# Transformer block with attention, SSD mixer and product-key expert feed-forward layer

A Trainium2 kernel in Tile, and a series of changes to it. Each change is traced through the code, then its result is given.

`main` traces both 512-token halves through attention, the SSD mixer, normalisation and the product-key `scores`, while `drive` interleaves two background streams through `step`: `urgent`, which routes tiles, and `side`, a queue that runs `modulation_rest` first and then gathers expert rows. Routing keeps 16 experts for each of 8 heads per token; tiles below `few[hb]` in a half go to `gathered`, and the others go to `spread`, which writes a gate table `g_d` to DRAM. `dense` then runs all experts in 128 groups for the `g_d` tiles, multiplying each group's activations by gates loaded into `gl` and accumulating in six PSUM banks. The single `gate` bank is shared by `gathered`, `routing` and `spread` under the `claimed` flag. Dependencies between accesses follow the order in which the code issues them, so `await_gates` drives the routing until `missing` is empty before `dense` loads gates.

## The inputs

The reference program's inputs, by name, type and shape:

~~~text
x: float32 [1, 1024, 1024]
c: float32 [1, 1024]
w_ada: float32 [1, 1024, 6144]
b_ada: float32 [1, 6144]
w_in: float32 [1, 1024, 10272]
conv_w: float32 [1, 4, 3072]
conv_b: float32 [1, 3072]
dt_bias: float32 [1, 32]
a_log: float32 [1, 32]
d_skip: float32 [1, 32]
ssd_norm_w: float32 [1, 2048]
lambda_q1: float32 [1, 64]
lambda_k1: float32 [1, 64]
lambda_q2: float32 [1, 64]
lambda_k2: float32 [1, 64]
da_subln_w: float32 [1, 128]
w_attn_branch: float32 [1, 1024, 1024]
w_ssd_branch: float32 [1, 2048, 1024]
w_out: float32 [1, 1024, 1024]
ln1_g: float32 [1, 1024]
ln1_b: float32 [1, 1024]
peer_w_query: float32 [1, 1024, 2048]
peer_sub_keys: float32 [1, 2, 128, 128]
peer_u: float32 [1, 16384, 1024]
peer_v: float32 [1, 16384, 1024]
ln2_g: float32 [1, 1024]
ln2_b: float32 [1, 1024]
~~~

## The kernel

This version passes the check below. Parts that the changes do not touch are left out, as marked.

~~~python
import math
from collections import deque
from contextlib import ExitStack
from itertools import chain, islice
from types import SimpleNamespace
import concourse.bass as bass
import concourse.tile as tile
from concourse import mybir
from concourse.masks import make_identity
F32 = mybir.dt.float32
F32R = mybir.dt.float32r
I32 = mybir.dt.int32
BF16 = mybir.dt.bfloat16
U32 = mybir.dt.uint32
AF = mybir.ActivationFunctionType
ALU = mybir.AluOpType
AX = mybir.AxisListType
P = 128
D = 1024
T = 1024
TH = 512
KD = 8
HEADS = 8
GROUPS = 4
NSEL = 128
NCAND = 50
OWN = 16
ALPHA = 2.0 ** 0.25
EPS = 1e-5
LAMBDA_INIT = 0.8 - 0.6 * math.exp(0.0)
BIG = 1.0e30
ROW_LEN = [16 // (i + 1) for i in range(8)]
ROW_OFF = [sum(ROW_LEN[:i]) for i in range(8)]
def bcast_rows(ap, offset, n, parts=P):
    return bass.AP(tensor=ap.tensor, offset=ap.offset + offset, ap=[[0, parts], [1, n]])
PACED = mybir.EngineType.DVE, mybir.EngineType.SP
class Block:
    n_two = 12
    n_four = 5
    n_row = 6
    n_row2 = 7
    lead = 12
    ahead = 1000000
    ratio = 0.55
    ratio1 = 0.8
    lag = 6, 2
    behind_by = 2
    rows_by = 4
    few = 2, 3
    banks = {"pj0": 1, "pj1": 1, "ms": 2, "S": 3, "gate": 1}
    def __init__(self, ctx, tc, a, out):
        self.tc, self.nc, self.a, self.out = tc, tc.nc, a, out
        self.ctx = ctx
    def setup(self):
        nc, tc, a, ctx = self.nc, self.tc, self.a, self.ctx
        self.dr = ctx.enter_context(tc.tile_pool(name="dr", bufs=1, space=bass.MemoryType.DRAM))
        self.ps = ctx.enter_context(tc.tile_pool(name="ps", bufs=2, space=bass.MemoryType.PSUM))
        cp, dr = self.cp, self.dr
        self.silu_c()
        self.ident = cp.tile([P, P], F32, name="ident")
        make_identity(nc, self.ident)
        self.ones = cp.tile([P, 1], F32, name="ones")
        nc.vector.memset(self.ones, 1.0)
        self.sel_last = cp.tile([P, P], F32, name="sel_last")
# ... lines 65 to 69 left out
        self.dist = cp.tile([P, T], F32, name="dist")
        nc.gpsimd.iota(
            self.dist, pattern=[[-1, T]], base=896, channel_multiplier=1,
            allow_small_or_imprecise_dtypes=True,
        )
        nc.gpsimd.affine_select(
# ... lines 76 to 78 left out
        self.tri = cp.tile([P, 384], F32, name="tri")
# ... lines 80 to 85 left out
        self.iota_c = cp.tile([P, P], F32, name="iota_c")
        nc.gpsimd.iota(
            self.iota_c, pattern=[[1, P]], base=0, channel_multiplier=0,
            allow_small_or_imprecise_dtypes=True,
        )
        self.own = []
        for i in range(2):
            self.own.append(cp.tile([P, 4, 31 + OWN], F32, name=f"own{i}"))
            nc.gpsimd.memset(self.own[i], 0.0)
        self.mod_d = dr.tile([24, P], F32, name="mod_d")
        self.cum_d = dr.tile([2, 32, TH], F32, name="cum_d")
        self.kT_d = dr.tile([HEADS, P, TH], F32, name="kT_d")
        self.v_d = dr.tile([HEADS, P, 4, P], F32, name="v_d")
        self.state_d = dr.tile([GROUPS, P, 512], F32, name="state_d")
        self.m_d = dr.tile([2, P, KD, TH], F32, name="m_d")
        self.b_d = dr.tile([2, P, KD, TH], F32, name="b_d")
        self.x1_d = dr.tile([T, D], F32, name="x1_d")
        self.h2_d = dr.tile([T, D], F32, name="h2_d")
        self.sc_d = dr.tile([8, P, 16, P], F32, name="sc_d")
        self.y_d = dr.tile([8, P, D], F32, name="y_d")
        self.h2s_d = [dr.tile([P, KD, TH - P * self.few[0]], F32R, name=f"h2s_d{i}") for i in range(2)]
        self.g_d = {
            hb * 4 + t: dr.tile([P, 16, P, 8], F32, name=f"g_d{hb * 4 + t}")
            for hb in range(2) for t in range(self.few[hb], 4)
        }
    def parameters(self):
        nc, a, cp = self.nc, self.a, self.cp
        def put(dst, src):
            i = nc.sync.dma_start(dst, src)
            self.behind(i.ins, self.after[i.ins.engine])
        def load(name, shape, src):
            t = cp.tile(shape, F32, name=name)
            put(t, src)
            return t
        conv_w = load("conv_w", [P, 24, 4], a["conv_w"])
        conv_b = load("conv_b", [P, 24], a["conv_b"])
        self.ln1 = load("ln1", [P, 2, KD], a["ln1"])
        self.norm_w = load("norm_w", [P, 16], a["norm_w"])
        subln = load("subln", [P, 1], a["subln"])
        dt_bias = load("dt_bias", [32, 1], a["dt_bias"])
        a_log = load("a_log", [32, 1], a["a_log"])
        self.dt_bias = dt_bias
        self.keysT = load("keysT", [P, 2, P], a["keysT"])
        self.conv_w, self.conv_b = conv_w, conv_b
        nc.vector.tensor_scalar_mul(conv_w, conv_w, 0.5)
        nc.vector.tensor_scalar_mul(conv_b, conv_b, 0.5)
        self.subln = cp.tile([P, 1], F32, name="sublns")
        nc.vector.tensor_scalar_mul(self.subln, subln, 1.0 - LAMBDA_INIT)
        self.dskip = cp.tile([P, 16], F32, name="dskip")
        ds = a["d_skip"]
        for hf in range(2):
            put(
                self.dskip[hf * 64 : hf * 64 + 64, :],
                bass.AP(tensor=ds.tensor, offset=ds.offset + hf, ap=[[0, 64], [2, 16]]),
            )
        self.neg_a = cp.tile([32, 1], F32, name="neg_a")
        nc.scalar.activation(self.neg_a, a_log, AF.Exp)
        nc.vector.tensor_scalar_mul(self.neg_a, self.neg_a, -1.0)
        lq = self.gp.tile([P, 4, 64], F32, name="lq", tag="val")
        for i in range(4):
            put(lq[:, i, :], bcast_rows(a["lambdas"], i * 64, 64))
        lp = self.gp.tile([P, 2, 64], F32, name="lp", tag="top")
        nc.vector.tensor_tensor(lp, lq[:, 0:2, :], lq[:, 2:4, :], op=ALU.mult)
        ls = cp.tile([P, 2], F32, name="ls")
        nc.vector.tensor_reduce(ls, lp, axis=AX.X, op=ALU.add)
        nc.scalar.activation(ls, ls, AF.Exp)
        self.neg_lam = cp.tile([P, 1], F32, name="neg_lam")
        nc.vector.scalar_tensor_tensor(
            self.neg_lam, ls[:, 1:2], -LAMBDA_INIT, ls[:, 0:1], op0=ALU.add, op1=ALU.subtract
        )
        self.halo = cp.tile([P, 24, 3], F32, name="halo")
        nc.vector.memset(self.halo, 0.0)
    def psum(self, name, tag=None):
        if tag is None:
            self.turn ^= 1
            tag = f"pj{self.turn}"
        return self.ps.tile([P, 512], F32, name=name, tag=tag, bufs=self.banks[tag])
    def two(self, name, shape=(P, 512), dtype=F32):
        return self.mp.tile(list(shape), dtype, name=name, tag="two", bufs=self.n_two)
    def four(self, name, shape=(P, 1024), dtype=F32):
        return self.mp.tile(list(shape), dtype, name=name, tag="four", bufs=self.n_four)
    def wsplit(self, src, kk=KD, scale=None, cols=P, after=None):
        nc, wp = self.nc, self.wp
        raw = wp.tile([P, kk, P], F32, name="wraw", tag="wraw", bufs=3)
        hi = wp.tile([P, kk, P], F32R, name="whi", tag="whi", bufs=2)
        lo = wp.tile([P, kk, P], F32R, name="wlo", tag="wlo", bufs=2)
        if cols < P:
            nc.vector.memset(raw, 0.0)
        nc.sync.dma_start(raw[:, :, :cols], src)
        if scale is None:
            nc.scalar.copy(hi, raw)
            i = nc.vector.tensor_tensor(lo, raw, hi.bitcast(F32), op=ALU.subtract)
        else:
            nc.scalar.activation(hi, raw, AF.Copy, scale=scale)
            i = nc.vector.scalar_tensor_tensor(
                lo, raw, scale, hi.bitcast(F32), op0=ALU.mult, op1=ALU.subtract
            )
        if after:
            self.behind(i.ins, after)
        return hi, lo
    def rsqrt(self, x, pool, name):
        nc = self.nc
        y, t = [pool.tile(list(x.shape), F32, name=name + c, tag=name + c, bufs=2) for c in "yt"]
# ... lines 189 to 196 left out
    def split(self, hi, lo, src):
        nc = self.nc
        nc.scalar.copy(hi, src)
        nc.vector.tensor_tensor(lo, src, hi.bitcast(F32), op=ALU.subtract)
    def proj(self, w, r, name, kk=KD, ps=None):
        ps = self.psum(name) if ps is None else ps
        self.projs([w], r, [ps], kk)
        return ps
    def parts(self, w, r, name):
        ps = self.psum(name)
        for k in (0, 3, 6):
            self.projs([w], r, [ps], ks=range(k, min(k + 3, KD)))
            if k < 6:
                yield 1.9
        return ps
    def projs(self, ws, r, pss, kk=KD, ks=None):
        first = True
        for k in ks or range(kk):
# ... lines 215 to 224 left out
    def behind(self, ins, name):
        self.tc.add_manual_dep(
            ins, name,
            mybir.DependencyInfo(mybir.DependencyClass.NoSync, mybir.DependencyReason.DATA),
            reason="order",
        )
    def turned(self, ps, src, inline=False):
        for tt in range(4):
            sl = slice(tt * P, tt * P + P)
            i = self.nc.tensor.transpose(ps[:, sl], src[:, sl], self.ident)
            if inline:
                self.behind(i.ins, self.last)
                self.last = i.ins.name
        return ps
    def silu_c(self):
        nc = self.nc
        self.b_col = self.cp.tile([P, 48], F32, name="b_col")
        self.acc = self.cp.tile([P, 48, 2], F32, name="mod_acc")
        self.mod = self.cp.tile([P, 48], F32, name="mod")
# ... lines 244 to 250 left out
        for i, tag in enumerate(("cand", "ci")):
            self.cs.append(self.gp.tile([P, 512], F32, name="cs", tag=tag, bufs=1))
# ... lines 253 to 268 left out
    def modulation_rest(self):
# ... lines 270 to 278 left out
        m = self.cp.tile([P, 24], F32, name="mod2")
# ... lines 280 to 284 left out
    def row(self, name):
        if self.dp and name == "grow":
            return self.dp.tile([P, D], F32, name=name, tag="row2", bufs=self.n_row2)
        return self.gp.tile([P, D], F32, name=name, tag="row", bufs=self.n_row)
    def hidden(self, hb):
        nc, a = self.nc, self.a
        hi = self.hp.tile([P, KD, TH], F32R, name="hhi", tag="hhi")
        lo = self.hp.tile([P, KD, TH], F32R, name="hlo", tag="hlo")
        for k in range(KD):
            x, h = self.two("xT"), self.two("hT")
            loads = [nc.sync.dma_start(x, a["xT"][k * P : k * P + P, hb * TH : hb * TH + TH])]
            if not hb:
                loads += [self.modulation(k), self.modulation(8 + k)]
                for i in loads:
                    if self.after:
                        self.behind(i.ins, self.after[i.ins.engine])
                    self.after = {i.ins.engine: i.ins.name}
            nc.scalar.activation(
                h, x, AF.Identity, scale=self.mod[:, 8 + k : 9 + k], bias=self.mod[:, k : k + 1]
            )
            if hb:
                nc.vector.tensor_copy(hi[:, k, :], h)
            else:
                nc.scalar.copy(hi[:, k, :], h)
            eng = nc.vector if hb else nc.gpsimd
            eng.tensor_tensor(lo[:, k, :], h, hi[:, k, :].bitcast(F32), op=ALU.subtract)
        return hi, lo
# ... lines 312 to 339 left out
    def head(self, hb, h, big, qkv):
# ... lines 341 to 346 left out
        hd.ms = self.mp.tile([P, 4], F32, name="att_m", tag="att_m", bufs=2)
        return hd
    def att_scores(self, u, j):
# ... lines 350 to 352 left out
        if j == 0:
            u.e, u.st = [], self.mp.tile([P, 10], F32, name="att_s", tag="att_s", bufs=6)
# ... lines 355 to 393 left out
    def att_values(self, u):
# ... lines 395 to 400 left out
        sq = self.mp.tile([P, P], F32, name="att_q", tag="att_q", bufs=2)
# ... lines 402 to 405 left out
    def att_norm(self, hd):
        nc, ms, on = self.nc, hd.ms, hd.on
        nc.vector.tensor_scalar(ms, ms, 1.0 / P, EPS, op0=ALU.mult, op1=ALU.add)
        rs = self.rsqrt(ms, self.mp, "att")
        nc.vector.tensor_tensor(on, on, rs.unsqueeze(2).to_broadcast([P, 4, P]), op=ALU.mult)
    def att_out(self, hd):
        ps = self.psum("ps_oT", tag="ms")
        for qt in range(4):
            self.nc.tensor.transpose(ps[:, qt * P : qt * P + P], hd.on[:, qt, :], self.ident)
        self.split(*hd.big, ps)
    def attention(self, hb, hT, heads, big, start):
        fill, prev, done = iter(()), None, None
        def more(n=1):
            for x in islice(fill, n):
                yield x
# ... lines 421 to 458 left out
    def bigs(self, n):
        return [
            [self.bp.tile([P, TH], F32R, name=x, tag=x, bufs=b) for x, b in (("bighi", 8), ("biglo", 9))]
            for _ in range(n)
        ]
    def held(self, tag):
        return self.bp.tile([P, TH], F32, name="held", tag=tag, bufs=8 if tag == "bighi" else 9)
    def join(self, big):
        return _Cat(big, 0), _Cat(big, 1)
    def attn_out(self, hb, hT, big):
        nc, a = self.nc, self.a
        for oc in range(KD):
            th = self.gate_of(64 + oc, hT)
            ps = self.proj(self.wsplit(a["w_attn"][oc], scale=self.subln), self.join(big), "ps_b")
            nc.vector.scalar_tensor_tensor(th, th, 1.0, ps, op0=ALU.add, op1=ALU.mult)
            nc.scalar.dma_start(self.m_d[hb, :, oc, :], th)
            yield 10.5
    def gate_of(self, blk, hT):
        ps = self.proj(self.wsplit(self.a["w_in"][blk]), hT, "ps_g")
        th = self.two("th")
        self.nc.scalar.activation(th, ps, AF.Tanh, scale=0.5)
        return th
# ... lines 481 to 506 left out
    def ssd_decays(self, hb, x, cum):
# ... lines 508 to 516 left out
        tok = mp.tile([P, 2, 4, 32], F32, name="dt_tok", tag="dt_tok")
# ... lines 518 to 524 left out
        ends = mp.tile([P, 2, 32], F32, name="ends", tag="ends")
        nc.vector.tensor_copy(ends.rearrange("p a b -> p (a b)"), ps[:, :64])
        dec = mp.tile([P, 4, 32], F32, name="dec", tag="dec")
# ... lines 528 to 533 left out
    def ssd_start(self, hb, hT, out):
        x, cum = yield from self.ssd_dt(hb, hT)
        yield 1.4
        bT = yield from self.conv(hb, 16, hT)
        yield 1.4
        out.append(self.ssd_decays(hb, x, cum))
        out += [bT, (yield from self.conv(hb, 20, hT))]
        yield 1.4
    def conv(self, hb, blk, hT):
        nc, a = self.nc, self.a
        ps = yield from self.parts(self.wsplit(a["w_in"][40 + blk]), hT, "ps_x")
        raw = self.mp.tile([P, TH + 3], F32, name="raw", tag="raw", bufs=2)
# ... lines 546 to 656 left out
    def gate_z(self, blk, hT, th):
        nc = self.nc
        ps = self.proj(self.wsplit(self.a["w_in"][24 + blk]), hT, "ps_z")
        nc.scalar.activation(th, ps, AF.Tanh, scale=0.5)
        nc.vector.scalar_tensor_tensor(th, th, 1.0, ps, op0=ALU.add, op1=ALU.mult)
    def ssd_gate(self, blk, xT, yp, y, zz):
        nc = self.nc
        nc.vector.scalar_tensor_tensor(
            y, xT, self.dskip[:, blk : blk + 1], yp, op0=ALU.mult, op1=ALU.add
        )
        nc.vector.scalar_tensor_tensor(y, y, 0.5, zz, op0=ALU.mult, op1=ALU.mult)
        nc.scalar.activation(zz, y, AF.Square)
# ... lines 669 to 676 left out
    def ssd(self, hb, hT, dts, bc, xT):
        big = []
        for g in range(GROUPS):
# ... lines 680 to 685 left out
            ssq = self.mp.tile([P, 4, 4], F32, name="ssq", tag="ssq", bufs=2)
# ... lines 687 to 716 left out
    def ssd_norm(self, g, ys, ssq):
        nc, mp = self.nc, self.mp
        r = mp.tile([P, 4], F32, name="ssd_r", tag="ssd_r", bufs=2)
# ... lines 720 to 761 left out
    def merged(self):
        nc = self.nc
        big = self.bigs(KD)
        for (hi, lo), m in zip(big, self.ms):
            nc.scalar.activation(hi, m, AF.Copy, scale=0.5)
            nc.vector.scalar_tensor_tensor(lo, m, 0.5, hi.bitcast(F32), op0=ALU.mult, op1=ALU.subtract)
        return big
    def moments(self, vs, pool, name, nb=2):
        nc, n = self.nc, len(vs)
        ag = pool.tile([P, n, 2], F32, name=name + "g", tag=name + "g", bufs=2)
        for i, v in enumerate(vs):
            bn = pool.tile([P, nb, 6], F32, name=name + "s", tag=name + "s", bufs=max(n, 2))
# ... lines 774 to 776 left out
        var = pool.tile([P, n], F32, name=name + "v", tag=name + "v", bufs=2)
        nc.vector.tensor_scalar_add(var, ag[:, :, 1], EPS)
        return ag[:, :, 0], self.rsqrt(var, pool, name)
    def post_norm(self, hb, mg, fill):
# ... lines 781 to 805 left out
        off = mp.tile([P, 4], F32, name="ln1o", tag="ln1o", bufs=2)
# ... lines 807 to 846 left out
        else:
            for k in range(KD):
                for part in range(2):
                    nc.gpsimd.dma_start(self.h2s_d[part][:, k, :], big[k][part][:, g0:])
    def rows_out(self, hb):
        nc = self.nc
        v, rows = self.late
        for tt in range(4):
            sl = slice(hb * TH + tt * P, hb * TH + tt * P + P)
            nc.vector.tensor_tensor(v[tt], v[tt], rows[0], op=ALU.mult)
            nc.vector.tensor_tensor(v[tt], v[tt], rows[1], op=ALU.add)
            nc.sync.dma_start(self.x1_d[sl, :], v[tt])
            if tt < self.few[hb]:
                h2 = self.row("h2")
                nc.vector.tensor_tensor(h2, v[tt], rows[2], op=ALU.mult)
                nc.vector.tensor_tensor(h2, h2, rows[3], op=ALU.add)
                nc.sync.dma_start(self.h2_d[sl, :], h2)
            yield
    def first_half(self):
        n = TH - P * self.few[0]
        r = []
        for part, nm in enumerate(("hhi", "hlo")):
            t = self.hp.tile([P, KD, TH], F32R, name=nm, tag=nm)
            self.nc.gpsimd.dma_start(t[:, :, :n], self.h2s_d[part])
            r.append(t[:, :, : n + TH - P * self.few[1]])
        return r
    def top16(self, val, idx, src, work):
        nc = self.nc
        nc.vector.max(val[:, 0:8], src)
        nc.vector.max_index(idx[:, 0:8], val[:, 0:8], src)
        nc.vector.match_replace(work, val[:, 0:8], src, -3.0e38)
        nc.vector.max(val[:, 8:16], work)
        nc.vector.max_index(idx[:, 8:16], val[:, 8:16], work)
    def scores(self, hb, hT):
        nc, a = self.nc, self.a
        rows = self.rows_out(hb)
        q, copies = [], [None, None]
        for hj in range(17):
            if hj >= 2:
                next(rows, None)
            new = {0: (0, 1), 1: (), 16: ()}.get(hj, (hj,))
            ps = [self.psum("ps_pq") for _ in new]
            self.projs([self.wsplit(a["w_query"][n], after=copies[-2]) for n in new], hT, ps)
            for x in ps:
                q.append(self.two("pq"))
                copies.append(nc.vector.tensor_copy(q[-1], x).ins.name)
            if hj:
                ps = self.psum("ps_sc", tag="ms")
                for tt in range(4):
                    i = nc.tensor.matmul(
                        ps[:, tt * P : tt * P + P], q[hj - 1][:, tt * P : tt * P + P],
                        self.keysT[:, (hj - 1) % 2, :], start=True, stop=True,
                    )
                    if tt == 0:
                        self.behind(i.ins, self.last)
                s = self.two("sc", (P, 4, P))
                i = nc.vector.tensor_copy(s.rearrange("p a b -> p (a b)"), ps)
                self.behind(i.ins, copies[-1])
                nc.scalar.dma_start(
                    self.sc_d[hb * 4 : hb * 4 + 4, :, hj - 1, :].rearrange("t p k -> p t k"), s
                )
            yield 6.0
    def route(self, tile_no):
        nc, gp = self.nc, self.gp
        small = lambda name, dt=F32, b=1: gp.tile([P, 8, 2, 16], dt, name=name, tag=name, bufs=b)
        val, idx = small("val"), small("idx", U32)
        fi = idx.bitcast(F32)
        for half in range(2):
            s = self.row("scr").rearrange("p (a b) -> p a b", a=8)
            nc.sync.dma_start(s, self.sc_d[tile_no, :, half * 8 : half * 8 + 8, :])
            for i in range(8):
                hj = half * 8 + i
                w = gp.tile([P, P], F32, name="tkw", tag="tkw", bufs=2)
                self.top16(val[:, hj // 2, hj % 2, :], idx[:, hj // 2, hj % 2, :], s[:, i, :], w)
                if i % 2:
                    yield 2.0
        flat = "p a b c -> p (a b c)"
        nc.vector.tensor_copy(fi.rearrange(flat), idx.rearrange(flat))
        nc.vector.tensor_scalar_mul(fi[:, :, 0, :], fi[:, :, 0, :], 128.0)
        cand, ci = [
            gp.tile([P, 512], F32, name=x, tag=x, bufs=1)[:, : 8 * NCAND].rearrange("p (a b) -> p a b", a=8)
            for x in ("cand", "ci")
        ]
        for dst, s in ((cand, val), (ci, fi)):
            for i in range(8):
                n = ROW_LEN[i]
                nc.vector.tensor_tensor(
                    dst[:, :, ROW_OFF[i] : ROW_OFF[i] + n], s[:, :, 1, 0:n],
                    s[:, :, 0, i : i + 1].to_broadcast([P, 8, n]), op=ALU.add,
                )
            nc.vector.tensor_tensor(
                dst[:, :, 42:50], s[:, :, 0, 8:16], s[:, :, 1, 0:1].to_broadcast([P, 8, 8]), op=ALU.add
            )
        yield 2.0
        top = gp.tile([P, 8, 16], F32, name="top", tag="top", bufs=1)
        pos = gp.tile([P, 8, 16], U32, name="pos", tag="pos", bufs=1)
        for h in range(8):
            w = gp.tile([P, P], F32, name="tkw", tag="tkw", bufs=2)
            self.top16(top[:, h, :], pos[:, h, :], cand[:, h, :], w[:, :NCAND])
        yield 4.0
        fpos = pos.bitcast(F32)
        nc.vector.tensor_copy(fpos.rearrange("p a b -> p (a b)"), pos.rearrange("p a b -> p (a b)"))
        fe = gp.tile([P, 8, 16], F32, name="fe", tag="fe", bufs=1)
        for h in range(8):
            oh = self.row("oh")[:, : 16 * NCAND].rearrange("p (a b) -> p a b", a=16)
            nc.vector.tensor_tensor(
                oh, fpos[:, h, :].unsqueeze(2).to_broadcast([P, 16, NCAND]),
                self.iota_c[:, :NCAND].unsqueeze(1).to_broadcast([P, 16, NCAND]), op=ALU.is_equal,
            )
            nc.vector.tensor_tensor(
                oh, oh, ci[:, h, :].unsqueeze(1).to_broadcast([P, 16, NCAND]), op=ALU.mult
            )
            nc.vector.tensor_reduce(fe[:, h, :], oh, axis=AX.X, op=ALU.add)
            yield 2.5
        g = gp.tile([P, 8, 16], F32, name="g", tag="g", bufs=3)
        nc.vector.tensor_tensor(g, top, top[:, :, 0:1].to_broadcast([P, 8, 16]), op=ALU.subtract)
        nc.scalar.activation(g, g, AF.Exp)
        sm = gp.tile([P, 8], F32, name="gsum", tag="gsum", bufs=1)
        nc.vector.tensor_reduce(sm, g, axis=AX.X, op=ALU.add)
        nc.vector.reciprocal(sm, sm)
        nc.vector.tensor_tensor(g, g, sm.unsqueeze(2).to_broadcast([P, 8, 16]), op=ALU.mult)
        self.routed = fe.rearrange("p a b -> p (a b)"), g.rearrange("p a b -> p (a b)")
    def gathered(self, tile_no):
        nc, a, gp = self.nc, self.a, self.gp
        ei, ej, g = self.picked[tile_no]
        t0 = tile_no * P
        h2 = self.row("gh2")
        nc.sync.dma_start(h2, self.h2_d[t0 : t0 + P, :])
        act = gp.tile([P, NSEL], F32, name="act", tag="act", bufs=1)
        for k in range(NSEL):
# ... lines 977 to 980 left out
            yield 1.2
        nc.scalar.activation(act, act, AF.Gelu)
        nc.vector.tensor_tensor(act, act, g, op=ALU.mult)
        yield from self.claim("side")
        ps = self.psum("ps_wT", tag="gate")
        self.inline(nc.tensor.transpose, ps[:, :P], act, self.ident)
        wt = gp.tile([P, P], F32, name="wt", tag="wt", bufs=1)
        nc.scalar.copy(wt, ps[:, :P])
        self.claimed = False
        n = 2 * OWN
        rows = deque()
        for k in range(P + self.rows_by):
            if k < P:
                b, r, half = k // n, k % n // 2, k % 2
                rows.append(self.gather(a["peer_v"], ej, b * n + half * OWN + r))
            if k >= self.rows_by and k % 2:
                j = k - self.rows_by
                b, r = j // n, j % n // 2
                if r == 0:
                    yield from self.claim("side")
                    ps = self.psum("ps_y", tag="gate")
                own = self.own[r // 2 % 2]
                if r % 2 == 0:
                    nc.vector.tensor_copy(
                        own[:, :, OWN - 1].rearrange("p (h r) -> p h r", h=2),
                        wt[:, b * n : b * n + n].rearrange("p (h r) -> p h r", h=2)[:, :, r : r + 2],
                    )
                for half in range(2):
                    v = rows.popleft()
                    left = own[:, half * 2 + r % 2, OWN - 1 - r : OWN + 31 - r]
                    for c in range(2):
                        at = 32 * (2 * c + half)
                        self.inline(
                            nc.tensor.matmul, ps[at : at + 32, :], left, v[:, c * 512 : c * 512 + 512],
                            start=r == 0, stop=r == OWN - 1, skip_group_check=True,
                        )
                if r == OWN - 1:
                    ys = gp.tile([P, 512], F32, name="ys", tag="ys", bufs=1)
                    nc.scalar.copy(ys, ps)
                    self.claimed = False
                    for half in range(2):
                        for c in range(2):
                            at = 32 * (2 * c + half)
                            t = b * n + half * OWN
                            nc.scalar.dma_start(self.y_d[tile_no, t : t + OWN, c * 512 : c * 512 + 512], ys[at : at + OWN, :])
            yield 1.2
        y = self.row("gy")
        nc.sync.dma_start(y, self.y_d[tile_no])
        self.finish(t0, y)
        del self.picked[tile_no]
    def gather(self, table, ei, k):
        r = self.row("grow")
        self.nc.gpsimd.indirect_dma_start(
            out=r, out_offset=None, in_=table,
            in_offset=bass.IndirectOffsetOnAxis(ap=ei[:, k : k + 1], axis=0),
        )
        return r
    def finish(self, t0, y, src=None):
        nc, a = self.nc, self.a
        x1, rows = self.row("gx1"), []
        nc.sync.dma_start(x1, self.x1_d[t0 : t0 + P, :])
        for r, off in ((self.mod_d, 2 * D), (a["ln2_g"], 0), (a["ln2_b"], 0)):
            rows.append(self.row("gr2"))
            nc.sync.dma_start(rows[-1], bcast_rows(r, off, D))
        if src is None:
            nc.vector.tensor_tensor(y, y, rows[0], op=ALU.mult)
        else:
            for c, ps in enumerate(src):
                cs = slice(c * 512, c * 512 + 512)
                nc.vector.tensor_tensor(y[:, cs], ps, rows[0][:, cs], op=ALU.mult)
        nc.vector.scalar_tensor_tensor(y, x1, ALPHA, y, op0=ALU.mult, op1=ALU.add)
        mean, rs = self.moments([y], self.gp, "ln2")
        nc.vector.scalar_tensor_tensor(y, y, mean, rows[1], op0=ALU.subtract, op1=ALU.mult)
        nc.vector.scalar_tensor_tensor(y, y, rs, rows[2], op0=ALU.mult, op1=ALU.add)
        nc.sync.dma_start(self.out[t0 : t0 + P, :], y)
    def routing(self, hb):
        nc, gp = self.nc, self.gp
        tiles = range(4 * hb, 4 * hb + 4)
        for t in reversed(tiles) if hb else tiles:
            while len(self.picked) == 3:
                yield 0.0
            yield from self.route(t)
            fe, g = self.routed
            if t < 4 * hb + self.few[hb]:
                ei, ej = [gp.tile([P, NSEL], I32, name=x, tag=x, bufs=3) for x in ("ei", "ej")]
                nc.vector.tensor_copy(ei, fe)
                yield from self.claim("urgent")
                ps = self.psum("ps_ej", tag="gate")
                self.inline(nc.tensor.transpose, ps[:, :P], fe, self.ident)
                nc.vector.tensor_copy(ej, ps[:, :P])
                self.claimed = False
                self.picked[t] = ei, ej, g
                self.side.append(self.gathered(t))
            else:
                yield from self.spread(t, fe, g)
                self.missing.discard(t)
    def spread(self, t, fe, g):
        nc, gp = self.nc, self.gp
        keys = self.row("keys")[:, : 2 * P].rearrange("p (a b) -> p a b", a=2)
        nc.vector.tensor_scalar(keys[:, 0], fe, 1.0 / 128, -127.0 / 256, op0=ALU.mult, op1=ALU.add)
        nc.vector.tensor_scalar(keys[:, 0], keys[:, 0], 12582912.0, 12582912.0, op0=ALU.add, op1=ALU.subtract)
        nc.vector.scalar_tensor_tensor(keys[:, 1], keys[:, 0], -128.0, fe, op0=ALU.mult, op1=ALU.add)
        yield from self.claim("urgent")
        ps = self.psum("ps_key", tag="gate")
        for i, x in enumerate((keys[:, 0], keys[:, 1], g)):
            self.inline(nc.tensor.transpose, ps[:, i * P : i * P + P], x, self.ident)
        at = gp.tile([P, 3, P], F32, name="at", tag="at", bufs=1)
        nc.scalar.copy(at.rearrange("p a b -> p (a b)"), ps[:, : 3 * P])
        self.claimed = False
        yield 2.0
        ready = deque()
        for k in range(P + self.behind_by):
            if k < P:
                first, second = [gp.tile([P, P], F32, name=x, tag=x, bufs=self.behind_by + 1) for x in ("first_k", "second_k")]
                nc.vector.tensor_scalar(
                    first, self.iota_c, at[:, 0, k : k + 1], at[:, 2, k : k + 1], op0=ALU.is_equal, op1=ALU.mult
                )
                nc.vector.tensor_scalar(second, self.iota_c, at[:, 1, k : k + 1], None, op0=ALU.is_equal)
                ready.append((first, second))
            if k >= self.behind_by:
                n = k - self.behind_by
                if n % 4 == 0:
                    yield from self.claim("urgent")
                    ps = self.psum("ps_gate", tag="gate")
                first, second = ready.popleft()
                self.inline(nc.tensor.matmul, ps[:, n % 4 * P : n % 4 * P + P], second, first, start=True, stop=True)
                if n % 8 == 0:
                    gs = gp.tile([P, D], F32, name="gs", tag="gs", bufs=1).rearrange("p (i t) -> p t i", t=8)
                if n % 4 == 3:
                    nc.scalar.copy(gs[:, n % 8 - 3 : n % 8 + 1, :], ps.rearrange("p (t i) -> p t i", t=4))
                    self.claimed = False
                if n % 8 == 7:
                    nc.scalar.dma_start(self.g_d[t][:, n // 8], gs.rearrange("p t i -> p i t"))
            if k % 2:
                yield 1.0
    def claim(self, who):
        while self.claimed:
            yield 0.0
        self.claimed = who
    def inline(self, op, *args, **kw):
        with self.tc.high_priority(offset=self.ahead):
            return op(*args, **kw)
    def dense(self, r):
        nc, a, dp = self.nc, self.a, self.dp
        tiles = list(self.g_d)
        n = P * len(tiles)
        acc = [
            self.psum("ps_v", tag=t) for t in ("S", "S", "S", "ms", "ms", "pj1")[: 2 * len(tiles)]
        ]
        ts, prev = deque(), None
        for e in range(P + self.lead + 1):
            if e < P:
                ps = self.psum("ps_u", tag="pj0")
                self.proj(self.wsplit(a["peer_uT"][e]), r, "ps_u", ps=ps[:, :n])
                t = dp.tile([P, n], F32, name="act_t", tag="act_t", bufs=self.lead + 2)
                nc.scalar.activation(t, ps[:, :n], AF.Gelu)
                ts.append(t)
                yield n / 512 * 5.2
            f = e - self.lead
            if f < 0:
                continue
            if f < P:
                if f % 8 == 0:
                    self.await_gates()
                    gt = dp.tile([P, len(tiles) * 16, 8, 8], F32, name="gl", tag="gl", bufs=2)
                    for i, t in enumerate(tiles):
                        nc.sync.dma_start(gt[:, i * 16 : i * 16 + 16], self.g_d[t][:, :, f : f + 8, :])
                t = ts.popleft()
                tv = t.rearrange("p (i t) -> p i t", t=8)
                nc.vector.tensor_tensor(tv, tv, gt[:, :, f % 8, :], op=ALU.mult)
                w = [dp.tile([P, n], F32R, name=x, tag=x, bufs=2) for x in ("ehi", "elo")]
                self.split(w[0], w[1], t)
            if prev:
                v = self.wsplit(a["peer_v"][(f - 1) * P : f * P, :].rearrange("p (k c) -> p k c", k=KD))
                for tt in range(len(tiles)):
                    for x, y in ((0, 0), (0, 1), (1, 0)):
                        for c in range(2):
                            nc.tensor.matmul(
                                acc[2 * tt + c], prev[x][:, tt * P : tt * P + P],
                                v[y].rearrange("p k c -> p (k c)")[:, c * 512 : c * 512 + 512],
                                start=f == 1 and x + y == 0, stop=f == P and x == 1,
                            )
                yield n / 512 * 5.2
            prev = w
        for i, t in enumerate(tiles):
            self.finish(t * P, self.row("dy"), src=acc[2 * i : 2 * i + 2])
            yield 1.0
    def await_gates(self):
        while self.missing:
            self.step(only=None if self.claimed == "side" else "urgent")
    def main(self):
        hT = self.hidden(0)
        self.parameters()
        self.side.append(self.modulation_rest())
        yield 10.0
        heads = []
        for hb in range(2):
            if not hb:
                yield from self.qkv(hb, 0, hT, heads)
            big, start = self.bigs(KD), []
            yield from self.attention(hb, hT, heads, big, start)
            dts, *bc = start
            xT = []
            for b in range(4):
                xT.append((yield from self.conv(hb, b, hT)))
                if b == 0:
                    self.att_out(self.last_head)
                yield 1.4
            yield from self.attn_out(hb, hT, big)
            yield from self.ssd(hb, hT, dts, bc, xT)
            if hb == 0:
                while self.mod2 is None:
                    self.step()
            heads, fill = [], iter(())
            big = self.merged()
            if hb == 0:
                hT = self.hidden(1)
                fill = chain(*[self.qkv(1, h, hT, heads) for h in range(2)])
                yield 10.0
            else:
                self.h2x = self.first_half()
            yield from self.post_norm(hb, big, fill)
            yield from self.scores(hb, self.h2T)
            if hb == 0:
                self.plan(0)
    def step(self, only=None):
        insts = self.nc.cur_bb.bb.instructions
        n = len(insts)
        cost = 0.0
        if self.urgent and only != "side":
            x = next(self.urgent, None)
            if x is None:
                self.urgent = None
            else:
                cost = x
        if self.side and only != "urgent":
            x = next(self.side[0], None)
            if x is None:
                self.side.popleft()
            else:
                cost += x
        for i in insts[n:]:
            if self.after.get(i.engine):
                self.behind(i, self.after[i.engine])
            if i.engine == mybir.EngineType.Pool:
                if self.pool:
                    self.behind(i, self.pool)
                self.pool = i.name
        return max(cost, 0.6)
    def drive(self, gen, ratio, lag):
        credit, last = 0.0, deque()
        while True:
            insts = self.nc.cur_bb.bb.instructions
            n = len(insts)
            with self.tc.high_priority(offset=self.ahead):
                cost = next(gen, None)
            if cost is None:
                self.after = {}
                return
            last.append({i.engine: i.name for i in insts[n:] if i.engine in PACED})
            if len(last) > lag:
                self.after.update(last.popleft())
            credit += cost * ratio
            while credit > 0 and (self.side or self.urgent):
                credit -= self.step()
            if not self.side and not self.urgent:
                credit = 0.0
    def plan(self, hb):
        while self.urgent:
            self.step()
        self.urgent = self.routing(hb)
    def run(self):
        tc = self.tc
        self.cp = self.ctx.enter_context(tc.tile_pool(name="cp", bufs=1))
        self.side = deque()
        self.after, self.last, self.pool = {}, None, None
        self.mod2, self.picked = None, {}
        self.missing = {hb * 4 + t for hb in range(2) for t in range(self.few[hb], 4)}
        self.turn, self.dp, self.urgent = 0, None, None
        self.claimed = False
        with ExitStack() as c:
            self.gp = c.enter_context(tc.tile_pool(name="gp", bufs=1))
            with tc.high_priority(offset=self.ahead):
                self.setup()
            self.hp = c.enter_context(tc.tile_pool(name="hp", bufs=1))
            self.wp = c.enter_context(tc.tile_pool(name="wp", bufs=1))
            with tc.tile_pool(name="bp", bufs=1) as self.bp, tc.tile_pool(name="mp", bufs=1) as self.mp:
                self.drive(self.main(), self.ratio, self.lag[0])
                while self.urgent:
                    self.step()
            with tc.tile_pool(name="dp", bufs=1) as self.dp:
                self.plan(1)
                self.drive(self.dense(self.h2x), self.ratio1, self.lag[1])
                while self.side or self.urgent:
                    self.step()
class _Cat:
    def __init__(self, pairs, i, first=0):
        self.t = [p[i][:, first:] for p in pairs]
    def __getitem__(self, key):
        s, k, c = key
        return self.t[k][s, c]
def layout(i):
    import numpy as np
    def blocks(w):
        k, n = w.shape
        return w.reshape(k // P, P, n // P, P).transpose(2, 1, 0, 3)
# ... lines 1287 to 1290 left out
    o = {
# ... lines 1292 to 1296 left out
        "w_in": blocks(main),
        "w_dt": w_in[:, 8192:8224].reshape(KD, P, 32).transpose(1, 0, 2),
        "conv_w": g["conv_w"].reshape(4, 24, P).transpose(2, 1, 0),
        "conv_b": g["conv_b"].reshape(24, P).T,
# ... lines 1301 to 1308 left out
        "w_out": blocks(g["w_out"]),
        "ln1": np.stack([g["ln1_g"].reshape(KD, P).T, g["ln1_b"].reshape(KD, P).T], axis=1),
        "ln1_g": g["ln1_g"],
        "ln1_b": g["ln1_b"],
        "w_query": blocks(g["peer_w_query"]),
        "keysT": g["peer_sub_keys"].transpose(2, 0, 1),
        "peer_u": g["peer_u"],
        "peer_uT": g["peer_u"].reshape(P, P, KD, P).transpose(0, 3, 2, 1),
        "peer_v": g["peer_v"],
        "ln2_g": g["ln2_g"],
        "ln2_b": g["ln2_b"],
    }
    return {k: np.ascontiguousarray(v) for k, v in o.items()}
def kernel(**inputs):
# ... lines 1323 to 1326 left out
    for name, v in layout(inputs).items():
        arrays[f"in_{name}"] = v
        args[name] = nc.dram_tensor(f"in_{name}", v.shape, mybir.dt.from_np(v.dtype), kind="ExternalInput").ap()
    out = nc.dram_tensor("out_0", (T, D), F32, kind="ExternalOutput").ap()
# ... lines 1331 to 1335 left out
~~~

## The check

Each version is built for the chip and then run in the instruction-level simulator with its race detector on. The run must end, and the outputs must be finite and agree with the reference within bounds. A version can fail by a data race (a PSUM bank conflict among them), a semaphore race, a deadlock, NaN or inf, wrong values, a read of memory that it has not written, or a refusal by the build. The simulator fills memory that was never written with NaN and refuses most reads of bytes that still belong to an earlier tile. Tile gives a tile its slot at its first write; tiles of one tag take their slots in the order in which the code first writes them, while other ready work may be reordered; a deadlock over slots is found when the kernel is built.

## Change 1, to the kernel above

~~~diff
--- before.py
+++ after.py
@@ -38,11 +38,10 @@
     n_two = 12
     n_four = 5
     n_row = 6
-    n_row2 = 7
-    lead = 12
+    n_row2 = 9
     ahead = 1000000
     ratio = 0.55
-    ratio1 = 0.8
+    ratio1 = 0.5
     lag = 6, 2
     behind_by = 2
     rows_by = 4
@@ -981,7 +980,7 @@
             yield 1.2
         nc.scalar.activation(act, act, AF.Gelu)
         nc.vector.tensor_tensor(act, act, g, op=ALU.mult)
-        yield from self.claim("side")
+        yield from self.claim()
         ps = self.psum("ps_wT", tag="gate")
         self.inline(nc.tensor.transpose, ps[:, :P], act, self.ident)
         wt = gp.tile([P, P], F32, name="wt", tag="wt", bufs=1)
@@ -997,7 +996,7 @@
                 j = k - self.rows_by
                 b, r = j // n, j % n // 2
                 if r == 0:
-                    yield from self.claim("side")
+                    yield from self.claim()
                     ps = self.psum("ps_y", tag="gate")
                 own = self.own[r // 2 % 2]
                 if r % 2 == 0:
@@ -1064,7 +1063,7 @@
             if t < 4 * hb + self.few[hb]:
                 ei, ej = [gp.tile([P, NSEL], I32, name=x, tag=x, bufs=3) for x in ("ei", "ej")]
                 nc.vector.tensor_copy(ei, fe)
-                yield from self.claim("urgent")
+                yield from self.claim()
                 ps = self.psum("ps_ej", tag="gate")
                 self.inline(nc.tensor.transpose, ps[:, :P], fe, self.ident)
                 nc.vector.tensor_copy(ej, ps[:, :P])
@@ -1080,7 +1079,7 @@
         nc.vector.tensor_scalar(keys[:, 0], fe, 1.0 / 128, -127.0 / 256, op0=ALU.mult, op1=ALU.add)
         nc.vector.tensor_scalar(keys[:, 0], keys[:, 0], 12582912.0, 12582912.0, op0=ALU.add, op1=ALU.subtract)
         nc.vector.scalar_tensor_tensor(keys[:, 1], keys[:, 0], -128.0, fe, op0=ALU.mult, op1=ALU.add)
-        yield from self.claim("urgent")
+        yield from self.claim()
         ps = self.psum("ps_key", tag="gate")
         for i, x in enumerate((keys[:, 0], keys[:, 1], g)):
             self.inline(nc.tensor.transpose, ps[:, i * P : i * P + P], x, self.ident)
@@ -1100,7 +1099,7 @@
             if k >= self.behind_by:
                 n = k - self.behind_by
                 if n % 4 == 0:
-                    yield from self.claim("urgent")
+                    yield from self.claim()
                     ps = self.psum("ps_gate", tag="gate")
                 first, second = ready.popleft()
                 self.inline(nc.tensor.matmul, ps[:, n % 4 * P : n % 4 * P + P], second, first, start=True, stop=True)
@@ -1113,10 +1112,10 @@
                     nc.scalar.dma_start(self.g_d[t][:, n // 8], gs.rearrange("p t i -> p i t"))
             if k % 2:
                 yield 1.0
-    def claim(self, who):
+    def claim(self):
         while self.claimed:
             yield 0.0
-        self.claimed = who
+        self.claimed = True
     def inline(self, op, *args, **kw):
         with self.tc.high_priority(offset=self.ahead):
             return op(*args, **kw)
@@ -1127,47 +1126,37 @@
         acc = [
             self.psum("ps_v", tag=t) for t in ("S", "S", "S", "ms", "ms", "pj1")[: 2 * len(tiles)]
         ]
-        ts, prev = deque(), None
-        for e in range(P + self.lead + 1):
+        prev = None
+        for e in range(P + 1):
             if e < P:
                 ps = self.psum("ps_u", tag="pj0")
                 self.proj(self.wsplit(a["peer_uT"][e]), r, "ps_u", ps=ps[:, :n])
-                t = dp.tile([P, n], F32, name="act_t", tag="act_t", bufs=self.lead + 2)
-                nc.scalar.activation(t, ps[:, :n], AF.Gelu)
-                ts.append(t)
-                yield n / 512 * 5.2
-            f = e - self.lead
-            if f < 0:
-                continue
-            if f < P:
-                if f % 8 == 0:
-                    self.await_gates()
+                if e % 8 == 0:
                     gt = dp.tile([P, len(tiles) * 16, 8, 8], F32, name="gl", tag="gl", bufs=2)
                     for i, t in enumerate(tiles):
-                        nc.sync.dma_start(gt[:, i * 16 : i * 16 + 16], self.g_d[t][:, :, f : f + 8, :])
-                t = ts.popleft()
+                        nc.sync.dma_start(gt[:, i * 16 : i * 16 + 16], self.g_d[t][:, :, e : e + 8, :])
+                t = dp.tile([P, n], F32, name="act_t", tag="act_t", bufs=3)
+                nc.scalar.activation(t, ps[:, :n], AF.Gelu)
                 tv = t.rearrange("p (i t) -> p i t", t=8)
-                nc.vector.tensor_tensor(tv, tv, gt[:, :, f % 8, :], op=ALU.mult)
+                nc.vector.tensor_tensor(tv, tv, gt[:, :, e % 8, :], op=ALU.mult)
                 w = [dp.tile([P, n], F32R, name=x, tag=x, bufs=2) for x in ("ehi", "elo")]
                 self.split(w[0], w[1], t)
+                yield n / 512 * 5.2
             if prev:
-                v = self.wsplit(a["peer_v"][(f - 1) * P : f * P, :].rearrange("p (k c) -> p k c", k=KD))
+                v = self.wsplit(a["peer_v"][(e - 1) * P : e * P, :].rearrange("p (k c) -> p k c", k=KD))
                 for tt in range(len(tiles)):
                     for x, y in ((0, 0), (0, 1), (1, 0)):
                         for c in range(2):
                             nc.tensor.matmul(
                                 acc[2 * tt + c], prev[x][:, tt * P : tt * P + P],
                                 v[y].rearrange("p k c -> p (k c)")[:, c * 512 : c * 512 + 512],
-                                start=f == 1 and x + y == 0, stop=f == P and x == 1,
+                                start=e == 1 and x + y == 0, stop=e == P and x == 1,
                             )
                 yield n / 512 * 5.2
             prev = w
         for i, t in enumerate(tiles):
             self.finish(t * P, self.row("dy"), src=acc[2 * i : 2 * i + 2])
             yield 1.0
-    def await_gates(self):
-        while self.missing:
-            self.step(only=None if self.claimed == "side" else "urgent")
     def main(self):
         hT = self.hidden(0)
         self.parameters()
@@ -1203,17 +1192,17 @@
             yield from self.scores(hb, self.h2T)
             if hb == 0:
                 self.plan(0)
-    def step(self, only=None):
+    def step(self):
         insts = self.nc.cur_bb.bb.instructions
         n = len(insts)
         cost = 0.0
-        if self.urgent and only != "side":
+        if self.urgent:
             x = next(self.urgent, None)
             if x is None:
                 self.urgent = None
             else:
                 cost = x
-        if self.side and only != "urgent":
+        if self.side:
             x = next(self.side[0], None)
             if x is None:
                 self.side.popleft()
~~~

The change removes the `lead` offset and `await_gates` from `dense`, makes `claim` a plain flag without an owner, and sets `n_row2` to 9 and `ratio1` to 0.5. Two things are to be checked: whether every write of `g_d` by `spread` comes before the load into `gl` that reads it, and whether the single `gate` bank has one holder at a time under the new `claim`.

`few = 2, 3` puts two tiles of the first half and the last tile of the second half in `g_d`. `run` drains `routing(0)` with `while self.urgent:`, so the first two are written. The third belongs to `routing(1)`, and `self.plan(1)` only stores that generator.

`drive` calls `next(gen, None)` on `dense` before its first `step`. That resumption runs `e = 0` up to `yield n / 512 * 5.2`, and it issues the load of `self.g_d[t][:, :, e : e + 8, :]` for all three tiles. A load covers all 16 slabs, while `spread` writes one slab, `self.g_d[t][:, n // 8]`, per eight tokens. None of the 16 writes of the third tile has been issued, and a read cannot depend on a write that the code issues after it. The load therefore fetches unwritten DRAM.

In `claim`, no `yield` stands between the test of `self.claimed` and its setting, and each holder clears it after its copy. The `gate` bank keeps one holder. The NaN is read by the load into `gl`.

Verdict: it produces NaN or inf.

Result: the version produced NaN or inf.

~~~text
NonfiniteError: g_d7_120 has 131072 nan elements, 100%
~~~

## Change 2, to the kernel above

~~~diff
--- before.py
+++ after.py
@@ -24,7 +24,7 @@
 GROUPS = 4
 NSEL = 128
 NCAND = 50
-OWN = 16
+OWN = 8
 ALPHA = 2.0 ** 0.25
 EPS = 1e-5
 LAMBDA_INIT = 0.8 - 0.6 * math.exp(0.0)
@@ -38,11 +38,10 @@
     n_two = 12
     n_four = 5
     n_row = 6
-    n_row2 = 7
-    lead = 12
+    n_row2 = 9
     ahead = 1000000
     ratio = 0.55
-    ratio1 = 0.8
+    ratio1 = 0.5
     lag = 6, 2
     behind_by = 2
     rows_by = 4
@@ -981,7 +980,7 @@
             yield 1.2
         nc.scalar.activation(act, act, AF.Gelu)
         nc.vector.tensor_tensor(act, act, g, op=ALU.mult)
-        yield from self.claim("side")
+        yield from self.claim()
         ps = self.psum("ps_wT", tag="gate")
         self.inline(nc.tensor.transpose, ps[:, :P], act, self.ident)
         wt = gp.tile([P, P], F32, name="wt", tag="wt", bufs=1)
@@ -997,7 +996,7 @@
                 j = k - self.rows_by
                 b, r = j // n, j % n // 2
                 if r == 0:
-                    yield from self.claim("side")
+                    yield from self.claim()
                     ps = self.psum("ps_y", tag="gate")
                 own = self.own[r // 2 % 2]
                 if r % 2 == 0:
@@ -1064,7 +1063,7 @@
             if t < 4 * hb + self.few[hb]:
                 ei, ej = [gp.tile([P, NSEL], I32, name=x, tag=x, bufs=3) for x in ("ei", "ej")]
                 nc.vector.tensor_copy(ei, fe)
-                yield from self.claim("urgent")
+                yield from self.claim()
                 ps = self.psum("ps_ej", tag="gate")
                 self.inline(nc.tensor.transpose, ps[:, :P], fe, self.ident)
                 nc.vector.tensor_copy(ej, ps[:, :P])
@@ -1080,7 +1079,7 @@
         nc.vector.tensor_scalar(keys[:, 0], fe, 1.0 / 128, -127.0 / 256, op0=ALU.mult, op1=ALU.add)
         nc.vector.tensor_scalar(keys[:, 0], keys[:, 0], 12582912.0, 12582912.0, op0=ALU.add, op1=ALU.subtract)
         nc.vector.scalar_tensor_tensor(keys[:, 1], keys[:, 0], -128.0, fe, op0=ALU.mult, op1=ALU.add)
-        yield from self.claim("urgent")
+        yield from self.claim()
         ps = self.psum("ps_key", tag="gate")
         for i, x in enumerate((keys[:, 0], keys[:, 1], g)):
             self.inline(nc.tensor.transpose, ps[:, i * P : i * P + P], x, self.ident)
@@ -1100,7 +1099,7 @@
             if k >= self.behind_by:
                 n = k - self.behind_by
                 if n % 4 == 0:
-                    yield from self.claim("urgent")
+                    yield from self.claim()
                     ps = self.psum("ps_gate", tag="gate")
                 first, second = ready.popleft()
                 self.inline(nc.tensor.matmul, ps[:, n % 4 * P : n % 4 * P + P], second, first, start=True, stop=True)
@@ -1113,10 +1112,10 @@
                     nc.scalar.dma_start(self.g_d[t][:, n // 8], gs.rearrange("p t i -> p i t"))
             if k % 2:
                 yield 1.0
-    def claim(self, who):
+    def claim(self):
         while self.claimed:
             yield 0.0
-        self.claimed = who
+        self.claimed = True
     def inline(self, op, *args, **kw):
         with self.tc.high_priority(offset=self.ahead):
             return op(*args, **kw)
@@ -1127,47 +1126,39 @@
         acc = [
             self.psum("ps_v", tag=t) for t in ("S", "S", "S", "ms", "ms", "pj1")[: 2 * len(tiles)]
         ]
-        ts, prev = deque(), None
-        for e in range(P + self.lead + 1):
+        prev = None
+        for e in range(P + 1):
             if e < P:
                 ps = self.psum("ps_u", tag="pj0")
                 self.proj(self.wsplit(a["peer_uT"][e]), r, "ps_u", ps=ps[:, :n])
-                t = dp.tile([P, n], F32, name="act_t", tag="act_t", bufs=self.lead + 2)
-                nc.scalar.activation(t, ps[:, :n], AF.Gelu)
-                ts.append(t)
-                yield n / 512 * 5.2
-            f = e - self.lead
-            if f < 0:
-                continue
-            if f < P:
-                if f % 8 == 0:
-                    self.await_gates()
+                if e % 8 == 0:
+                    while self.missing:
+                        self.step()
                     gt = dp.tile([P, len(tiles) * 16, 8, 8], F32, name="gl", tag="gl", bufs=2)
                     for i, t in enumerate(tiles):
-                        nc.sync.dma_start(gt[:, i * 16 : i * 16 + 16], self.g_d[t][:, :, f : f + 8, :])
-                t = ts.popleft()
+                        nc.sync.dma_start(gt[:, i * 16 : i * 16 + 16], self.g_d[t][:, :, e : e + 8, :])
+                t = dp.tile([P, n], F32, name="act_t", tag="act_t", bufs=3)
+                nc.scalar.activation(t, ps[:, :n], AF.Gelu)
                 tv = t.rearrange("p (i t) -> p i t", t=8)
-                nc.vector.tensor_tensor(tv, tv, gt[:, :, f % 8, :], op=ALU.mult)
+                nc.vector.tensor_tensor(tv, tv, gt[:, :, e % 8, :], op=ALU.mult)
                 w = [dp.tile([P, n], F32R, name=x, tag=x, bufs=2) for x in ("ehi", "elo")]
                 self.split(w[0], w[1], t)
+                yield n / 512 * 5.2
             if prev:
-                v = self.wsplit(a["peer_v"][(f - 1) * P : f * P, :].rearrange("p (k c) -> p k c", k=KD))
+                v = self.wsplit(a["peer_v"][(e - 1) * P : e * P, :].rearrange("p (k c) -> p k c", k=KD))
                 for tt in range(len(tiles)):
                     for x, y in ((0, 0), (0, 1), (1, 0)):
                         for c in range(2):
                             nc.tensor.matmul(
                                 acc[2 * tt + c], prev[x][:, tt * P : tt * P + P],
                                 v[y].rearrange("p k c -> p (k c)")[:, c * 512 : c * 512 + 512],
-                                start=f == 1 and x + y == 0, stop=f == P and x == 1,
+                                start=e == 1 and x + y == 0, stop=e == P and x == 1,
                             )
                 yield n / 512 * 5.2
             prev = w
         for i, t in enumerate(tiles):
             self.finish(t * P, self.row("dy"), src=acc[2 * i : 2 * i + 2])
             yield 1.0
-    def await_gates(self):
-        while self.missing:
-            self.step(only=None if self.claimed == "side" else "urgent")
     def main(self):
         hT = self.hidden(0)
         self.parameters()
@@ -1203,17 +1194,17 @@
             yield from self.scores(hb, self.h2T)
             if hb == 0:
                 self.plan(0)
-    def step(self, only=None):
+    def step(self):
         insts = self.nc.cur_bb.bb.instructions
         n = len(insts)
         cost = 0.0
-        if self.urgent and only != "side":
+        if self.urgent:
             x = next(self.urgent, None)
             if x is None:
                 self.urgent = None
             else:
                 cost = x
-        if self.side and only != "urgent":
+        if self.side:
             x = next(self.side[0], None)
             if x is None:
                 self.side.popleft()
~~~

The change sets `OWN` to 8, removes the `lead` offset from `dense`, replaces `await_gates` with a loop of plain `step` calls, and drops the owner from `claim`. Two things are to be checked: whether the loop on `missing` ends with all of `g_d` written before `gl` is loaded, and whether the `own` slices fill every partition of `ps_y` that `ys` copies.

`missing` starts with the three `g_d` tiles; `routing(0)` discards two and is drained before `dp` opens. At `e = 0` the loop calls `self.step()`, which resumes `urgent` and `side` once each. `picked` holds at most the two gathered tiles of the first half, so `while len(self.picked) == 3` does not stop the last tile, which `reversed(tiles)` routes first. If `gathered` holds the bank, `side` is still resumed and clears `claimed` at `r == OWN - 1`. `missing.discard(t)` follows the sixteenth slab write, so the loop ends with every write issued before the `gl` loads.

With `OWN = 8`, `left` spans columns 7-r to 38-r of a 39-column row: 32 columns, with the weight from column 7 at position r and zeros elsewhere. `at` takes 0, 32, 64 and 96, so the outputs cover all 128 partitions. `start=r == 0` clears only the quadrant written, as the Trainium skill's PSUM page states, so the four groups share the bank safely. Row `at + r` holds token `b * n + half * OWN + r`, the one gathered.

Verdict: it passes the check.

Result: the version passed the check.

## Change 3, on top of change 2

~~~diff
--- before.py
+++ after.py
@@ -89,7 +89,7 @@
         )
         self.own = []
         for i in range(2):
-            self.own.append(cp.tile([P, 4, 31 + OWN], F32, name=f"own{i}"))
+            self.own.append(cp.tile([P, OWN * 2 * OWN], F32, name=f"own{i}"))
             nc.gpsimd.memset(self.own[i], 0.0)
         self.mod_d = dr.tile([24, P], F32, name="mod_d")
         self.cum_d = dr.tile([2, 32, TH], F32, name="cum_d")
@@ -908,8 +908,7 @@
     def route(self, tile_no):
         nc, gp = self.nc, self.gp
         small = lambda name, dt=F32, b=1: gp.tile([P, 8, 2, 16], dt, name=name, tag=name, bufs=b)
-        val, idx = small("val"), small("idx", U32)
-        fi = idx.bitcast(F32)
+        val, idx, fi = small("val"), small("idx", U32), small("fi")
         for half in range(2):
             s = self.row("scr").rearrange("p (a b) -> p a b", a=8)
             nc.sync.dma_start(s, self.sc_d[tile_no, :, half * 8 : half * 8 + 8, :])
@@ -943,7 +942,7 @@
             w = gp.tile([P, P], F32, name="tkw", tag="tkw", bufs=2)
             self.top16(top[:, h, :], pos[:, h, :], cand[:, h, :], w[:, :NCAND])
         yield 4.0
-        fpos = pos.bitcast(F32)
+        fpos = gp.tile([P, 8, 16], F32, name="fpos", tag="fpos", bufs=1)
         nc.vector.tensor_copy(fpos.rearrange("p a b -> p (a b)"), pos.rearrange("p a b -> p (a b)"))
         fe = gp.tile([P, 8, 16], F32, name="fe", tag="fe", bufs=1)
         for h in range(8):
@@ -995,22 +994,21 @@
             if k >= self.rows_by and k % 2:
                 j = k - self.rows_by
                 b, r = j // n, j % n // 2
+                own = self.own[b % 2]
                 if r == 0:
+                    nc.vector.tensor_copy(
+                        bass.AP(tensor=own.tensor, offset=own.offset, ap=[own.ap[0], [2 * OWN + 1, OWN], [OWN, 2]]),
+                        wt[:, b * n : b * n + n].rearrange("p (h r) -> p r h", h=2),
+                    )
                     yield from self.claim()
                     ps = self.psum("ps_y", tag="gate")
-                own = self.own[r // 2 % 2]
-                if r % 2 == 0:
-                    nc.vector.tensor_copy(
-                        own[:, :, OWN - 1].rearrange("p (h r) -> p h r", h=2),
-                        wt[:, b * n : b * n + n].rearrange("p (h r) -> p h r", h=2)[:, :, r : r + 2],
-                    )
+                left = own.rearrange("p (r h c) -> p r h c", r=OWN, h=2)
                 for half in range(2):
                     v = rows.popleft()
-                    left = own[:, half * 2 + r % 2, OWN - 1 - r : OWN + 31 - r]
                     for c in range(2):
                         at = 32 * (2 * c + half)
                         self.inline(
-                            nc.tensor.matmul, ps[at : at + 32, :], left, v[:, c * 512 : c * 512 + 512],
+                            nc.tensor.matmul, ps[at : at + OWN, :], left[:, r, half], v[:, c * 512 : c * 512 + 512],
                             start=r == 0, stop=r == OWN - 1, skip_group_check=True,
                         )
                 if r == OWN - 1:
@@ -1072,7 +1070,6 @@
                 self.side.append(self.gathered(t))
             else:
                 yield from self.spread(t, fe, g)
-                self.missing.discard(t)
     def spread(self, t, fe, g):
         nc, gp = self.nc, self.gp
         keys = self.row("keys")[:, : 2 * P].rearrange("p (a b) -> p a b", a=2)
@@ -1132,8 +1129,6 @@
                 ps = self.psum("ps_u", tag="pj0")
                 self.proj(self.wsplit(a["peer_uT"][e]), r, "ps_u", ps=ps[:, :n])
                 if e % 8 == 0:
-                    while self.missing:
-                        self.step()
                     gt = dp.tile([P, len(tiles) * 16, 8, 8], F32, name="gl", tag="gl", bufs=2)
                     for i, t in enumerate(tiles):
                         nc.sync.dma_start(gt[:, i * 16 : i * 16 + 16], self.g_d[t][:, :, e : e + 8, :])
@@ -1246,7 +1241,6 @@
         self.side = deque()
         self.after, self.last, self.pool = {}, None, None
         self.mod2, self.picked = None, {}
-        self.missing = {hb * 4 + t for hb in range(2) for t in range(self.few[hb], 4)}
         self.turn, self.dp, self.urgent = 0, None, None
         self.claimed = False
         with ExitStack() as c:
~~~

The change packs `own` into `OWN`-column blocks, narrows the `ps_y` matmul outputs, gives `fi` and `fpos` separate tiles, and removes `missing` while keeping the `picked` wait. Two things are to be checked: whether `dense` loads `gl` only from parts of `g_d` that `spread` has already written, and whether the matmuls write every partition of `ps_y` that `ys` copies.

`plan(1)` only stores `routing(1)`, and the first resumption of `dense` loads all 16 slabs of every `g_d` tile. Without `missing`, the last tile's slabs are unwritten there, which is a fault. It comes second: `run` drains `routing(0)` before it opens `dp` and traces `dense`, and the other place is reached inside that drain or earlier.

The matmuls write `ps[at : at + OWN, :]` for `at` 0, 32, 64 and 96, which is 32 partitions. `nc.scalar.copy(ys, ps)` reads all 128. Each `step` resumes both generators once. While the first `gathered` makes its 128 activation yields, routing makes 18 for the next tile, 18 + 66 for the first spread tile and 18 for the second: 120. The second `spread` then claims the bank every two resumptions, and five separate `ps_wT` from `ps_y`, so `ps_gate` held the bank last, over all 128 partitions.

The copy thus reads 96 partitions that still belong to `ps_gate`, which the simulator refuses. On a chip this read would do no harm, since `y_d` takes only `ys[at : at + OWN, :]`.

Verdict: it reads memory that it has not written, or goes out of bounds.

Result: the version read memory that it had not written, or went out of bounds.

~~~text
RuntimeError: Attempt to read data for psum tensor ps_y_17142 (id: 851) accessed memory that's potentially conflicting with
  - ps_gate_17118 (line 161, 
~~~
